# A change to a kernel

A Trainium2 kernel in raw Bass. Each change is traced through the code before it is run; then its result is given, and at the end why.

## The inputs

From the reference program:

~~~python
D_MODEL = 1024
BATCH = 1
SEQ = 256
DEPTH = 2
CHUNK = 64
N_MIXERS = 2
N_HEADS_A = 16
HEAD_DIM_A = D_MODEL // N_HEADS_A
LEFT_CHUNKS = 8
BAND = (LEFT_CHUNKS + 1) * CHUNK
REL_CLIP = 128
N_HEADS_B = 16
HEAD_DIM_B = D_MODEL // N_HEADS_B
SB_BLOCK = 128
D_FF = 2816
ALPHA = (2.0 * DEPTH) ** 0.25
BETA = (8.0 * DEPTH) ** -0.25
LN_EPS = 1e-5
N_A_LAYERS = (DEPTH + N_MIXERS - 1) // N_MIXERS
N_B_LAYERS = DEPTH // N_MIXERS
kernel_name = "hybrid_chunked_relbias_stickbreaking_macaron_deepnorm"
_drawn_inputs = setup_inputs
def setup_inputs(seed: int = 0) -> dict:
    key = jax.random.key(seed)
    ks = jax.random.split(key, 16)
    d_sc = D_MODEL ** -0.5
    f_sc = D_FF ** -0.5
    x = jax.random.normal(ks[0], (BATCH, SEQ, D_MODEL), jnp.float32)
    def qkv_weights(k, n):
        kq, kk, kv = jax.random.split(k, 3)
        wq = jax.random.normal(kq, (n, D_MODEL, D_MODEL), jnp.float32) * d_sc
        wk = jax.random.normal(kk, (n, D_MODEL, D_MODEL), jnp.float32) * d_sc
        wv = jax.random.normal(kv, (n, D_MODEL, D_MODEL), jnp.float32) * (d_sc * BETA)
        return jnp.concatenate([wq, wk, wv], axis=-1)
    w_qkv_a = qkv_weights(ks[1], N_A_LAYERS)
    w_o_a = jax.random.normal(ks[2], (N_A_LAYERS, D_MODEL, D_MODEL), jnp.float32) * (d_sc * BETA)
    rel_bias = jax.random.normal(ks[3], (2 * REL_CLIP + 1, N_HEADS_A), jnp.float32) * 0.5
    w_qkv_b = qkv_weights(ks[4], N_B_LAYERS)
    w_o_b = jax.random.normal(ks[5], (N_B_LAYERS, D_MODEL, D_MODEL), jnp.float32) * (d_sc * BETA)
    ffn_w_gate = jax.random.normal(ks[6], (DEPTH, 2, D_MODEL, D_FF), jnp.float32) * d_sc
    ffn_w_up = jax.random.normal(ks[7], (DEPTH, 2, D_MODEL, D_FF), jnp.float32) * d_sc
    ffn_w_down = jax.random.normal(ks[8], (DEPTH, 2, D_FF, D_MODEL), jnp.float32) * (f_sc * BETA)
    ln_g = 1.0 + 0.02 * jax.random.normal(ks[9], (DEPTH, 3, D_MODEL), jnp.float32)
    ln_b = 0.02 * jax.random.normal(ks[10], (DEPTH, 3, D_MODEL), jnp.float32)
    return {"x": x, "w_qkv_a": w_qkv_a, "w_o_a": w_o_a, "rel_bias": rel_bias,
            "w_qkv_b": w_qkv_b, "w_o_b": w_o_b, "ffn_w_gate": ffn_w_gate,
            "ffn_w_up": ffn_w_up, "ffn_w_down": ffn_w_down, "ln_g": ln_g, "ln_b": ln_b}
def setup_inputs(seed=0):
    import zlib
    import numpy as np
    out = dict(_drawn_inputs(seed))
    spreads = {}
    factors = {'rel_bias': 4.443}
    for name, (base, spread) in spreads.items():
        noise = np.random.default_rng([zlib.crc32(name.encode()), seed]).standard_normal(out[name].shape)
        drawn = base * np.exp(spread * noise) if base else spread * noise
        out[name] = __import__('jax').numpy.asarray(drawn.astype(out[name].dtype))
    for name, factor in factors.items():
        out[name] = (out[name] * factor).astype(out[name].dtype)
    return out
~~~

## The kernel

This version passes the check below. Parts that the changes do not touch are left out, as marked.

~~~python
from contextlib import ExitStack
import concourse.bass as bass
from concourse import mybir
F32 = mybir.dt.float32
F32R = mybir.dt.float32r
ALU = mybir.AluOpType
ACT = mybir.ActivationFunctionType
AX_X = mybir.AxisListType.X
P = 128
SEQ, D, FF, HEADS, HD = 256, 1024, 2816, 16, 64
DEPTH = 2
ROWS = SEQ // P
KD = D // P
KF = FF // P
HALF = D // 2
CHUNK_F = 256
CHUNKS = FF // CHUNK_F
CLIP = 128
ATT_CHUNK = 64
GROUP = 4
GROUPS = HEADS // GROUP
PAIRS = HEADS // 2
SCALE = HD ** -0.5
ALPHA = (2.0 * DEPTH) ** 0.25
EPS = 1e-5
MASKED = -1e30
EARLY = [(0, 0, 1), (0, 1, 2), (0, 2, 3), (0, 3, 4), (1, 0, 2), (1, 2, 4)]
WARM_UP = 10
FIRST_ROW = 2 * CHUNK_F + SEQ
FIRST_X = [(0, 1), (1, 2), (2, 3), (3, 4), (4, 6), (6, 8)]
TURN_BETWEEN = [(6, 0), (7, 1)]
TURN_BETWEEN_MIX = [(3, 0), (5, 1)]
HELD = 3
RAW = 4
SPLIT = 5
UNITS_FFN = 2 * CHUNKS + KF // 2
VPARTS = 2
UNITS_MIX = 2 * VPARTS + PAIRS + GROUPS
FFN_UNIT = [0, UNITS_FFN + UNITS_MIX, 2 * UNITS_FFN + UNITS_MIX, 3 * UNITS_FFN + 2 * UNITS_MIX]
MIX_UNIT = [UNITS_FFN, 3 * UNITS_FFN + UNITS_MIX]
UNITS = 4 * UNITS_FFN + 2 * UNITS_MIX
FFN_NORM = [0, 2, 3, 5]
MIX_NORM = [1, 4]
PIECES = [(0, 2), (2, 4), (4, 8)]
PARTS = len(PIECES)
NORMS = 3 * DEPTH
NORM_UNIT = [MIX_UNIT[0], FFN_UNIT[1], FFN_UNIT[2], MIX_UNIT[1], FFN_UNIT[3], UNITS]
NORM_SCALE = [(2 * ALPHA, 4 * EPS), (ALPHA, EPS), (2 * ALPHA, 4 * EPS)] * DEPTH
MIX_ORDER = [("v", 0, 0), ("v", 0, 1), ("qk", 0), ("v", 1, 0), ("qk", 1), ("v", 1, 1), ("qk", 2), ("qk", 3),
             ("qk", 4), ("qk", 5), ("o", 0), ("qk", 6), ("o", 1), ("qk", 7), ("o", 2), ("o", 3)]
RELEASED = [("v", 0, 0), ("v", 0, 1), ("qk", 0), ("qk", 1), ("qk", 2), ("qk", 3), ("qk", 4), ("v", 1, 0),
            ("qk", 5), ("v", 1, 1), ("qk", 6), ("qk", 7), ("o", 0), ("o", 1), ("o", 2), ("o", 3)]
FILL_FIRST = [("v", 0, (0, 1, 2, 3))]
FILL = [[("v", 0, (4, 5))], [("v", 0, (6, 7))], [("v", 1, (0, 1))], [("v", 1, (2, 3))], [("v", 1, (4, 5, 6, 7))],
        [("o", 0, 0, 0)], [("o", 1, 0, 0)],
        [("o", 0, 0, 1), ("o", 0, 1, 0), ("o", 0, 1, 1), ("o", 1, 0, 1), ("o", 2, 0, 0)]]
FILL_TURNED = [("o", 2, 0, 1)]
LAST_OUT = [("o", 1, 1, 0), ("o", 1, 1, 1), ("o", 2, 1, 0), ("o", 2, 1, 1), ("o", 3, 1, 0)]
V_COPIED = {1: 0, 4: 1}
FFN_SLOTS = [j % 4 for j in range(24)] + [4, 0, 1, 2, 3, 0, 4, 2, 3]
MIX_SLOTS = [0, 1, 4, 2, 3, 0, 4, 1, 3, 4, 1, 3, 2, 0, 3, 4]
SLOT = (FFN_SLOTS + MIX_SLOTS + FFN_SLOTS) * DEPTH
assert len(SLOT) == UNITS and len(FFN_SLOTS) == UNITS_FFN and len(MIX_SLOTS) == UNITS_MIX
assert sorted(RELEASED) == sorted(MIX_ORDER)
def mix_unit(m, *unit):
    return MIX_UNIT[m] + MIX_ORDER.index(unit)
def uses_done(n):
    for at in MIX_UNIT:
        if at <= n < at + UNITS_MIX:
            return at + RELEASED.index(MIX_ORDER[n - at]) + 1
    return n + 1
def former(n):
    return max((k for k in range(n) if SLOT[k] == SLOT[n]), default=None)
HI_EARLY = [7, 8, None, None, 12, 13, None, 16]
HI_LATE = [None, 9, 10, 11, None, 14, 15, 17]
LO_EARLY = [None, 8, None, None, 12, 13, None, 16]
LO_LATE = [7, 9, 10, 11, None, 14, 15, 17]
KEYS = 384
SPANS = [(256, 384), (0, 256)]
DIAG = 128
def build(nc, x_in, first_in, units, bias, ln_g, ln_b, table, out):
    with ExitStack() as ctx:
        def sb(name, shape, dt=F32):
            return ctx.enter_context(nc.sbuf_tensor(name, shape, dt))
        def sem(name):
            return ctx.enter_context(nc.semaphore(name))
# ... lines 87 to 93 left out
        hT_hi = sb("hT_hi", [P, KF, SEQ], F32R)
        hT_lo = sb("hT_lo", [P, KF, SEQ], F32R)
# ... lines 96 to 98 left out
        def in_hT(which, name, shape):
            size = 4 * shape[1] * shape[2]
            place[which] += size
            assert place[which] <= room[which]
            return nc.alloc_sbuf_tensor_at(name, shape, F32, offset=place[which] - size)
        first = nc.alloc_sbuf_tensor_at("first", [P, KD * FIRST_ROW], F32, offset=room[1] - 4 * KD * FIRST_ROW)
        qkT = [in_hT(0, f"qkT{p}", [P, 2, SEQ]) for p in range(2)]
        v = in_hT(0, "v", [P, ROWS, D])
        probs = [in_hT(1, f"probs{p}", [P, 2, KEYS]) for p in range(2)]
        stick = in_hT(1, "stick", [P, 2, KEYS])
        probsT = in_hT(1, "probsT", [P, 2, KEYS])
        gate_act = sb("gate_act", [P, ROWS, CHUNK_F])
        hidden = sb("hidden", [P, ROWS, CHUNK_F])
        both = sb("both", [P, 2, SEQ])
        hiddenT = sb("hiddenT", [P, SEQ])
        gain = sb("gain", [P, D])
        shift = sb("shift", [P, D])
        rel = [sb(f"rel{p}", [P, 2, 2 * P]) for p in range(2)]
        ident = sb("ident", [P, P])
        restart = sb("restart", [P, KEYS])
        stats = sb("stats", [P, 2, 6])
        mean_var = sb("mean_var", [P, 2])
        var_eps = sb("var_eps", [P, 1])
# ... lines 122 to 128 left out
        psum = ctx.enter_context(nc.psum_tensor("psum", [P, 8, 512], F32))
        GU = [[psum[:, 0, :], psum[:, 1, :]], [psum[:, 2, :], psum[:, 3, :]]]
        TILE = [psum[:, 2:4, :], psum[:, 0:2, :]]
        TURN = psum[:, 4, :]
        Y = [[psum[:, 5, :], psum[:, 6, :]], [psum[:, 7, :], psum[:, 3, :]]]
        def XT(piece):
            a, b = PIECES[piece]
            return psum[:, 4 + piece, 0:(b - a) * P]
        Y_MIX = [[psum[:, 7, :], psum[:, 2, :]], [psum[:, 3, :], psum[:, 1, :]]]
        QK = psum[:, 2:4, :]
        SCORES = [psum[:, 0:2, 0:KEYS], psum[:, 5:7, 0:KEYS]]
        HEADOUT = psum[:, 4, 0:SEQ]
        def V_ACC(part, r):
            return psum[:, r if part == 0 else 7, :]
        raw_loaded = [sem(f"raw_loaded{s}") for s in range(RAW)]
        hi_done, lo_done, unit_used = sem("hi_done"), sem("lo_done"), sem("unit_used")
        first_loaded = [sem(f"first_loaded{i}") for i in range(len(FIRST_X))]
        first_x_loaded = sem("first_x_loaded")
        early_hi, early_lo = sem("early_hi"), sem("early_lo")
        x_loaded = sem("x_loaded")
        norm_loaded = sem("norm_loaded")
# ... lines 150 to 164 left out
        probs_ready, probsT_psum, probsT_done = sem("probs_ready"), sem("probsT_psum"), sem("probsT_done")
        headout_done, headout_hi, headout_lo = sem("headout_done"), sem("headout_hi"), sem("headout_lo")
# ... lines 167 to 171 left out
        def as_gu(t):
            return t.rearrange("p (k n) -> p k n", k=KD // 2) if isinstance(t, bass.AP) else as_gu(t[:])
        def as_qkv(t):
            return t[:].rearrange("p (k n) -> p k n", k=KD)
        def as_rows(t):
            return t.rearrange("p (k n) -> p k n", k=2) if isinstance(t, bass.AP) else as_rows(t[:])
        def first_w(i):
            a, b = FIRST_X[i]
            return first[:, a * FIRST_ROW:a * FIRST_ROW + (b - a) * 2 * CHUNK_F].rearrange(
                "p (k n) -> p k n", k=b - a)
        def first_x(i):
            a, b = FIRST_X[i]
            return first[:, b * FIRST_ROW - (b - a) * SEQ:b * FIRST_ROW].rearrange("p (k n) -> p k n", k=b - a)
        def loads(n):
            return n // RAW + int(n % RAW >= 2)
        def steps(f, c, j):
            return c * 2 + (f * 2 * (CHUNKS - 1) + j + 1)
        def hT_count(f, c, j=1):
            return c * 2 + (f * (2 * CHUNKS - 1) + j + 1)
        def early_wait(eng, k, early, done):
            for i, (n, a, b) in enumerate(EARLY):
                if 4 * n + a == k and b < 4:
                    eng.wait_ge(early, sum(x[2] < 4 for x in EARLY[:i + 1]))
                elif 4 * n + a == k:
                    eng.wait_ge(done, n + 1)
        def wait_v(eng, m, part, r):
            if r == 0:
                eng.wait_ge(v_done, m * VPARTS + part + 1)
            else:
                eng.wait_ge(unit_used, uses_done(mix_unit(m, "v", part, 1)))
        @block.sync
        def _(sp):
            def slot_free(n):
                sp.wait_ge(lo_done, n - RAW + 1)
# ... lines 206 to 224 left out
            for r in range(ROWS):
                for half in range(2):
                    sp.wait_ge(x_ready, ((NORMS - 1) * ROWS + r) * PARTS + 2 + half)
                    rows, cols = slice(r * P, (r + 1) * P), slice(half * HALF, (half + 1) * HALF)
                    sp.dma_start(out[0, rows, cols], x[:, r, cols]).then_inc(stored, 16)
            sp.wait_ge(stored, 2 * 16 * ROWS)
        @block.tensor
        def _(pe):
            def unit_ready(n):
                pe.wait_ge(lo_done, n + 1)
            def transpose_x(t, r, pieces):
                for piece in pieces:
                    pe.wait_ge(x_ready, ((t - 1) * ROWS + r) * PARTS + piece + 1)
                    if r > 0:
                        pe.wait_ge(xT_lo_done, ROWS * PARTS * t + piece + 1)
                    a, b = PIECES[piece]
                    for k in range(a, b):
                        last = pe.transpose(XT(piece)[:, (k - a) * P:(k - a + 1) * P],
                                            x[:, r, k * P:(k + 1) * P], ident[:])
                    last.then_inc(xT_psum, 1)
            def xT_ready(t, r, k):
                for piece, (a, _) in enumerate(PIECES):
                    if a == k:
                        pe.wait_ge(xT_lo_done, (ROWS * t + r) * PARTS + piece + 1)
            def three(acc, st, mv, first, last):
                pe.matmul(acc, st[0], mv[0], start=first, stop=False)
                pe.matmul(acc, st[0], mv[1], start=False, stop=False)
                return pe.matmul(acc, st[1], mv[0], start=False, stop=last)
# ... lines 253 to 338 left out
            def ffn_matmul(f, t, finish):
# ... lines 340 to 342 left out
                else:
                    gate_up(0, 0, 0, n0, False, t, TURN_BETWEEN).then_inc(gu_done, 1)
                    transpose_x(t, 1, (2,))
                    gate_up(1, 0, 0, n0, True, t).then_inc(unit_used, 1)
                chunk_tiles(f, 1, 1, n0 + 2, (lambda: turn_hidden((f * CHUNKS + 1) * ROWS)) if f > 0 else None)
                with pe.Fori(1, CHUNKS // 2) as i:
# ... lines 349 to 362 left out
                for r in range(ROWS):
                    for half in range(2):
# ... lines 365 to 372 left out
                        if not (r == 1 and half == 1):
                            last.then_inc(y_done, 1)
            def v_block(m, part, r, ks, t=None, between=()):
                for k in ks:
                    kh, kk = divmod(k, 4)
                    n = mix_unit(m, "v", part, kh)
                    if r == 0 and kk == 0:
                        unit_ready(n)
                    if (part, r, k) == (1, 1, 0):
                        pe.wait_ge(v_copied, m * 4 + 3)
                    for at, piece in between:
                        if at == k:
                            transpose_x(t, 1, (piece,))
                    if t is not None:
                        xT_ready(t, r, k)
                    rows = slice(r * P, (r + 1) * P)
                    last = three(V_ACC(part, r), (xT_hi[:, k, rows], xT_lo[:, k, rows]),
                                 (as_gu(w_hi[SLOT[n]])[:, kk, :], as_gu(w_lo[SLOT[n]])[:, kk, :]),
                                 k == 0, k == KD - 1)
                    if r == 1 and kk == 3:
                        last.then_inc(unit_used, 1)
                    elif k == KD - 1:
                        last.then_inc(v_done, 1)
            def qk_block(m, pp):
                n = mix_unit(m, "qk", pp)
                hi, lo = as_qkv(w_hi[SLOT[n]]), as_qkv(w_lo[SLOT[n]])
                unit_ready(n)
                if pp > 0:
                    pe.wait_ge(qk_ready, m * PAIRS + pp)
                for k in range(KD):
                    for which in range(2):
                        pe.matmul(QK[:, which, :], hi[:, k, which * P:(which + 1) * P], xT[:, k, :, :],
                                  start=k == 0, stop=False)
                    for which in range(2):
                        last = pe.matmul(QK[:, which, 0:SEQ], lo[:, k, which * P:(which + 1) * P], xT[:, k, 0, :],
                                         start=False, stop=k == KD - 1)
                last.then_inc(unit_used, 1)
            def out_half(m, g, r, half, kks=(0, 1)):
                n = mix_unit(m, "o", g)
                if (r, half) == (0, 0):
                    unit_ready(n)
                if (g, r, half) == (0, 0, 0):
                    pe.wait_ge(v_copied, m * 4 + 4)
                if (g, r, half) == (0, 1, 1):
                    pe.wait_ge(probsT_done, (m + 1) * PAIRS - 1)
                last = half_block(r, half, g, n, GROUPS,
                                  lambda kk: pe.wait_ge(headout_lo, m * PAIRS + 2 * g + kk + 1), Y_MIX, kks)
                if kks == (0,):
                    return
                if (r, half) == (1, 1):
                    last.then_inc(unit_used, 1)
                elif g == GROUPS - 1:
                    last.then_inc(y_done, 1)
            def scores(m, pp):
                pe.wait_ge(qk_ready, m * PAIRS + pp + 1)
                if pp == 0:
                    pe.wait_ge(v_copied, m * 4 + 2)
                else:
                    pe.wait_ge(probsT_done, m * PAIRS + pp - 1)
                q, k = qkT[pp % 2][:, 0, :], qkT[pp % 2][:, 1, :]
                for r, (a, b) in enumerate(SPANS):
                    for h in range(2):
                        part = slice(h * HD, (h + 1) * HD)
                        last = pe.matmul(SCORES[pp % 2][:, h, a:b], q[part, r * P:(r + 1) * P], k[part, 0:b - a],
                                         start=True, stop=True)
                last.then_inc(scores_done, 1)
            def turn_probs(m, pp):
                pe.wait_ge(probs_ready, m * PAIRS + pp + 1)
                pr = probs[pp % 2]
                for h in range(2):
                    for to, at in ((0, 2 * P), (P, 0), (2 * P, P)):
                        last = pe.transpose(SCORES[pp % 2][:, h, to:to + P], pr[:, h, at:at + P], ident[:])
                last.then_inc(probsT_psum, 1)
            def head_out(m, pp):
                pe.wait_ge(probsT_done, m * PAIRS + pp + 1)
                if m * PAIRS + pp > 0:
                    pe.wait_ge(headout_lo, m * PAIRS + pp)
                if pp == GROUPS:
                    pe.wait_ge(v_copied, m * 4 + 4)
                for h in range(2):
                    acc = HEADOUT[h * HD:(h + 1) * HD, :]
                    cols = slice((2 * pp + h) * HD, (2 * pp + h + 1) * HD)
                    pe.matmul(acc, v[:, 0, cols], probsT[:, h, 0:2 * P], start=True, stop=False)
                    last = pe.matmul(acc[:, P:2 * P], v[:, 1, cols], probsT[:, h, 2 * P:3 * P],
                                     start=False, stop=True)
                last.then_inc(headout_done, 1)
            def fill(m, todo):
                if todo[0] == "v":
                    v_block(m, 1, todo[1], todo[2])
                else:
                    out_half(m, *todo[1:])
            def mixer_matmul(m, t, finish):
                v_block(m, 0, 0, range(KD), t, TURN_BETWEEN)
                transpose_x(t, 1, (2,))
                v_block(m, 0, 1, range(KD), t)
                qk_block(m, 0)
                for todo in FILL_FIRST:
                    fill(m, todo)
                scores(m, 0)
                for pp in range(PAIRS):
                    if pp + 1 < PAIRS:
                        qk_block(m, pp + 1)
                    for todo in FILL[pp]:
                        fill(m, todo)
                    if pp > 0:
                        head_out(m, pp - 1)
                    if pp + 1 < PAIRS:
                        scores(m, pp + 1)
                    turn_probs(m, pp)
                for todo in FILL_TURNED:
                    fill(m, todo)
                head_out(m, PAIRS - 1)
                for kk in range(2):
                    for half in range(2):
                        out_half(m, GROUPS - 1, 0, half, kks=(kk,))
                for todo in LAST_OUT:
                    fill(m, todo)
                finish((0, 1))
                out_half(m, GROUPS - 1, 1, 1)
                finish((2,))
            pe.wait_ge(zeroed, 1)
            for _ in range(WARM_UP):
# ... lines 495 to 503 left out
        def _(act):
            def load_table(function):
                act.activation(unread[:], power[:], function)
            def hi_part(n, raw_slot, count, slot, before):
                act.wait_ge(raw_loaded[raw_slot], count * 32)
                if before is not None:
                    act.wait_ge(unit_used, before)
                act.activation(w_hi[slot][:], raw[raw_slot][:], ACT.Copy).then_inc(hi_done, 1)
            def hi_unit(n):
                if n < UNITS:
                    before = former(n)
                    hi_part(n, n % RAW, loads(n), SLOT[n], None if before is None else uses_done(before))
            def hi_early(i):
                n, a, b = EARLY[i]
                act.wait_ge(first_loaded[i], 16)
                act.activation(as_gu(w_hi[n])[:, a:b, :], first_w(i),
                               ACT.Copy).then_inc(early_hi if b < 4 else hi_done, 1)
            def silu_first(f, r):
                if r == 0:
# ... lines 523 to 526 left out
            def hT_hi_first(f):
                act.wait_ge(hT_psum, f)
                act.activation(hT_hi[:, 0:2, :], TURN.rearrange("p (k n) -> p k n", k=2),
                               ACT.Copy).then_inc(hT_hi_done, 1)
            def small_copy(f, c, j):
                if j == 0:
                    act.wait_ge(gu_done, c + (f * CHUNKS + 1))
                else:
                    act.wait_ge(unit_used, c * 2 + (FFN_UNIT[f] + 2))
                act.activation(both[:], TILE[j][:, :, SEQ:], ACT.Copy).then_inc(small_copied, 1)
            def silu_tile(f, c, j):
                act.wait_ge(summed, steps(f, c, j))
                act.activation(gate_act[:, 0, :], both[:, 0, :], ACT.Silu).then_inc(silu_done, 1)
            def hT_hi_tile(f, c, j):
                act.wait_ge(hidden_done, c * 2 + (f * CHUNKS * ROWS + j + 1))
                act.activation(hT_hi[:, bass.ds(c * 2 + j, 1), :], hiddenT[:].rearrange("p (k n) -> p k n", k=1),
                               ACT.Copy).then_inc(hT_hi_done, 1)
            def xT_hi_part(t, r, pieces=range(PARTS)):
                for piece in pieces:
                    a, b = PIECES[piece]
                    act.wait_ge(xT_psum, (ROWS * (t - 1) + r) * PARTS + piece + 1)
                    act.activation(xT_hi[:, a:b, r * P:(r + 1) * P],
                                   XT(piece).rearrange("p (k n) -> p k n", n=P), ACT.Copy).then_inc(xT_hi_done, 1)
            def ffn_scalar(f, t):
                n0 = FFN_UNIT[f]
# ... lines 552 to 587 left out
                for d in range(3, KF // 2 + 2):
                    hi_unit(n0 + d)
            def copy_v(m, part, r):
                wait_v(act, m, part, r)
                act.activation(v[:, r, part * HALF:(part + 1) * HALF], V_ACC(part, r), ACT.Copy).then_inc(v_copied, 1)
            def qk_copy(m, pp):
                act.wait_ge(unit_used, uses_done(mix_unit(m, "qk", pp)))
                if m * PAIRS + pp > 0:
                    act.wait_ge(qk_ready, m * PAIRS + pp)
                act.activation(both[:], QK[:, :, SEQ:], ACT.Copy).then_inc(qk_copied, 1)
            def exps(m, pp):
                par = pp % 2
                for h in range(2):
                    for r, (a, b) in enumerate(SPANS):
                        j = 2 * h + r
                        act.wait_ge(biased_done, 4 * pp + j + 1)
                        act.activation(probs[par][:, h, a:b], probs[par][:, h, a:b], ACT.Exp,
                                       bias=neg_top[:, par, j:j + 1], scale=-1.0,
                                       accum_out=total[:, par, j:j + 1]).then_inc(exp_done, 1)
            def sigmoids(m, pp):
                act.wait_ge(scores_done, m * PAIRS + pp + 1)
                if pp >= 1:
                    act.wait_ge(probs_ready, m * PAIRS + pp)
                act.activation(stick[:], SCORES[pp % 2], ACT.Sigmoid, scale=-SCALE).then_inc(sigmoid_done, 1)
                if pp >= 2:
                    act.wait_ge(probsT_psum, m * PAIRS + pp - 1)
                act.activation(probs[pp % 2][:], SCORES[pp % 2], ACT.Sigmoid, scale=SCALE).then_inc(sigmoid_done, 1)
            def probsT_copy(m, pp):
                act.wait_ge(probsT_psum, m * PAIRS + pp + 1)
                if m * PAIRS + pp > 0:
                    act.wait_ge(headout_done, m * PAIRS + pp)
                act.activation(probsT[:], SCORES[pp % 2], ACT.Copy).then_inc(probsT_done, 1)
            def headout_hi_part(m, pp):
                act.wait_ge(headout_done, m * PAIRS + pp + 1)
                act.activation(hT_hi[:, pp, :], HEADOUT, ACT.Copy).then_inc(headout_hi, 1)
            def mixer_scalar(m, t):
                n0 = MIX_UNIT[m]
                weights = exps if m % 2 == 0 else sigmoids
                hi_unit(n0 + 2)
                xT_hi_part(t, 1)
                copy_v(m, 0, 0)
                hi_unit(n0 + 3)
                load_table(ACT.Exp if m % 2 == 0 else ACT.Sigmoid)
                copy_v(m, 0, 1)
                hi_unit(n0 + 4)
                hi_unit(n0 + 5)
                qk_copy(m, 0)
                hi_unit(n0 + 6)
                for pp in range(PAIRS):
                    if m % 2 == 0 and pp > 0:
                        probsT_copy(m, pp - 1)
                    weights(m, pp)
                    if m % 2 == 1 and pp > 0:
                        probsT_copy(m, pp - 1)
                    if HI_EARLY[pp]:
                        hi_unit(n0 + HI_EARLY[pp])
                    if pp + 1 < PAIRS:
                        qk_copy(m, pp + 1)
                    if HI_LATE[pp]:
                        hi_unit(n0 + HI_LATE[pp])
                    if pp in V_COPIED:
                        copy_v(m, 1, V_COPIED[pp])
                    if pp > 0:
                        headout_hi_part(m, pp - 1)
                probsT_copy(m, PAIRS - 1)
                headout_hi_part(m, PAIRS - 1)
                load_table(ACT.Silu)
            def xT_first(piece):
                a, b = FIRST_X[piece]
                if piece == 0:
                    act.wait_ge(first_x_loaded, 16)
                else:
                    act.wait_ge(first_loaded[piece], 16)
                act.activation(xT_hi[:, a:b, :], first_x(piece), ACT.Copy).then_inc(xT_hi_done, 1)
            act.dma_start(first[:, 2 * CHUNK_F:FIRST_ROW], first_in[0:P, 2 * CHUNK_F:]).then_inc(first_x_loaded, 16)
            act.wait_ge(const_ready, 1)
# ... lines 664 to 676 left out
        def _(dve):
            def lo_part(n, raw_slot, slot):
                dve.wait_ge(hi_done, n + 1)
                dve.tensor_tensor(w_lo[slot][:], raw[raw_slot][:], w_hi[slot][:], ALU.subtract).then_inc(lo_done, 1)
            def lo_unit(n):
                if n < UNITS:
                    lo_part(n, n % RAW, SLOT[n])
            def lo_early(i):
                n, a, b = EARLY[i]
                early_wait(dve, 4 * n + a, early_hi, hi_done)
                dve.tensor_tensor(as_gu(w_lo[n])[:, a:b, :], first_w(i), as_gu(w_hi[n])[:, a:b, :],
                                  ALU.subtract).then_inc(early_lo if b < 4 else lo_done, 1)
            def hidden_rows(f, r):
                dve.wait_ge(silu_done, f * CHUNKS * ROWS + r + 1)
                dve.tensor_tensor(hidden[:, r, :], GU[0][r][:, CHUNK_F:], gate_act[:, r, :],
                                  ALU.mult).then_inc(hidden_done, 1)
            def hT_lo_first(f):
                dve.wait_ge(hT_hi_done, hT_count(f, 0))
                dve.tensor_tensor(hT_lo[:, 0:2, :], TURN.rearrange("p (k n) -> p k n", k=2),
                                  hT_hi[:, 0:2, :], ALU.subtract).then_inc(hT_lo_done, 1)
            def add_small(f, c, j):
                dve.wait_ge(small_copied, steps(f, c, j))
                dve.tensor_tensor(both[:], TILE[j][:, :, 0:SEQ], both[:], ALU.add).then_inc(summed, 1)
            def hidden_tile(f, c, j):
                dve.wait_ge(silu_done, c * 2 + (f * CHUNKS * ROWS + j + 1))
                dve.tensor_tensor(hiddenT[:], both[:, 1, :], gate_act[:, 0, :], ALU.mult).then_inc(hidden_done, 1)
            def hT_lo_tile(f, c, j):
                dve.wait_ge(hT_hi_done, hT_count(f, c, j))
                at = bass.ds(c * 2 + j, 1)
                dve.tensor_tensor(hT_lo[:, at, :], hiddenT[:].rearrange("p (k n) -> p k n", k=1), hT_hi[:, at, :],
                                  ALU.subtract).then_inc(hT_lo_done, 1)
            def xT_lo_part(t, r, pieces=range(PARTS)):
                for piece in pieces:
# ... lines 710 to 712 left out
                    dve.tensor_tensor(xT_lo[dst], XT(piece).rearrange("p (k n) -> p k n", n=P), xT_hi[dst],
                                      ALU.subtract).then_inc(xT_lo_done, 1)
            def norm(l, r, split_too=False):
                scale, eps = NORM_SCALE[l]
                at = ROWS * l + r
                if at == 0:
                    dve.wait_ge(x_loaded, 16)
                halves = [slice(half * HALF, (half + 1) * HALF) for half in range(2)]
                for half, cols in enumerate(halves):
                    if r == 1 and half == 1:
                        dve.wait_ge(unit_used, NORM_UNIT[l])
                    else:
                        dve.wait_ge(y_done, 3 * l + 2 * r + half + 1)
                    dve.scalar_tensor_tensor(x[:, r, cols], x[:, r, cols], scale,
                                             (Y_MIX if l in MIX_NORM else Y)[r][half],
                                             ALU.mult, ALU.add).then_inc(resid_done, 1)
                    dve.wait_ge(resid_done, 2 * at + half + 1)
                    dve.bn_stats(stats[:, half, :], x[:, r, cols]).then_inc(stats_done, 1)
                    if split_too and half == (1 if l in MIX_NORM else 0):
                        xT_lo_part(l + 1, 0, (2,))
                dve.wait_ge(stats_done, 2 * at + 2)
                dve.bn_aggr(mean_var[:], stats[:].rearrange("p a b -> p (a b)")).then_inc(mean_done, 1)
                dve.wait_ge(mean_done, at + 1)
                dve.tensor_scalar(var_eps[:], mean_var[:, 1:2], eps, None, ALU.add).then_inc(eps_done, 1)
                dve.wait_ge(norm_loaded, 32 * (l + 1))
                pieces = [slice(a * P, b * P) for a, b in PIECES]
                def gained(piece):
                    cols = pieces[piece]
                    dve.scalar_tensor_tensor(x[:, r, cols], x[:, r, cols], mean_var[:, 0:1], gain[:, cols],
                                             ALU.subtract, ALU.mult).then_inc(gained_done, 1)
                def finished(piece):
                    cols = pieces[piece]
                    if piece == 0:
                        dve.wait_ge(rstd_done, at + 1)
                    dve.wait_ge(gained_done, PARTS * at + piece + 1)
                    dve.scalar_tensor_tensor(x[:, r, cols], x[:, r, cols], rstd[:, 0:1], shift[:, cols],
                                             ALU.mult, ALU.add).then_inc(x_ready, 1)
                gained(0)
                gained(1)
                finished(0)
                finished(1)
                gained(2)
                if split_too:
                    xT_lo_part(l + 1, r, (0,))
                finished(2)
                if split_too:
                    xT_lo_part(l + 1, r, (1, 2))
            def ffn_vector(f, t):
# ... lines 761 to 798 left out
                norm(FFN_NORM[f], 0)
            def soften(m, pp):
                par = pp % 2
                dve.wait_ge(scores_done, m * PAIRS + pp + 1)
                dve.wait_ge(rel_loaded[par], 32 * (pp // 2 + 1))
                if pp >= 2:
                    dve.wait_ge(probsT_psum, pp - 1)
                    dve.wait_ge(exp_done, 4 * (pp - 1))
                for h in range(2):
                    for r, (a, b) in enumerate(SPANS):
                        j = 2 * h + r
                        dve.tensor_tensor_reduce(probs[par][:, h, a:b], SCORES[par][:, h, a:b],
                                                 rel[par][:, h, 0:b - a][:, ::-1], -SCALE, 3.0e38, ALU.add, ALU.min,
                                                 neg_top[:, par, j:j + 1]).then_inc(biased_done, 1)
            def normalise(m, pp):
                par = pp % 2
                dve.wait_ge(exp_done, 4 * (pp + 1))
                dve.reciprocal(inv_total[:, par, :], total[:, par, :]).then_inc(inv_done, 1)
                dve.wait_ge(inv_done, pp + 1)
                for h in range(2):
                    for r, (a, b) in enumerate(SPANS):
                        j = 2 * h + r
                        last = dve.tensor_scalar(probs[par][:, h, a:b], probs[par][:, h, a:b],
                                                 inv_total[:, par, j:j + 1], None, ALU.mult)
                last.then_inc(probs_ready, 1)
# ... lines 824 to 828 left out
            def break_sticks(m, pp):
                dve.wait_ge(masked_done, 2 * pp + 2)
                dve.wait_ge(stick_done, 2 * pp + 2)
                dve.tensor_tensor(probs[pp % 2][:, :, 0:KEYS - 1], probs[pp % 2][:, :, 0:KEYS - 1],
                                  stick[:, :, 1:KEYS], ALU.mult).then_inc(probs_ready, 1)
            def qk_add(m, pp):
                dve.wait_ge(qk_copied, m * PAIRS + pp + 1)
                if pp >= 2:
                    dve.wait_ge(scores_done, m * PAIRS + pp - 1)
                dve.tensor_tensor(qkT[pp % 2][:], QK[:, :, 0:SEQ], both[:], ALU.add).then_inc(qk_ready, 1)
            def headout_lo_part(m, pp):
                dve.wait_ge(headout_hi, m * PAIRS + pp + 1)
                dve.tensor_tensor(hT_lo[:, pp, :], HEADOUT, hT_hi[:, pp, :],
                                  ALU.subtract).then_inc(headout_lo, 1)
            def mixer_vector(m, t):
                n0 = MIX_UNIT[m]
                norm(t - 1, 1, split_too=True)
                for n in range(n0 + 2, n0 + 6):
                    lo_unit(n)
                qk_add(m, 0)
                lo_unit(n0 + 6)
                for pp in range(PAIRS):
                    if m % 2 == 0:
                        soften(m, pp)
                        normalise(m, pp)
                    else:
                        sticks(m, pp)
                        break_sticks(m, pp)
                    if LO_EARLY[pp]:
                        lo_unit(n0 + LO_EARLY[pp])
                    if pp + 1 < PAIRS:
                        qk_add(m, pp + 1)
                        if LO_LATE[pp]:
                            lo_unit(n0 + LO_LATE[pp])
                    if pp > 0:
                        headout_lo_part(m, pp - 1)
                lo_unit(n0 + LO_LATE[PAIRS - 1])
                headout_lo_part(m, PAIRS - 1)
                norm(t, 0)
            def xT_first(piece):
                a, b = FIRST_X[piece]
                dve.wait_ge(xT_hi_done, piece + 1)
                dve.tensor_tensor(xT_lo[:, a:b, :], first_x(piece), xT_hi[:, a:b, :],
                                  ALU.subtract).then_inc(xT_lo_done, 1)
            dve.memset(hiddenT[:], 0.0).then_inc(zeroed, 1)
            for i in range(len(EARLY)):
                xT_first(i)
                lo_early(i)
            for m in range(DEPTH):
# ... lines 878 to 886 left out
        def _(pool):
            def load_norm(l):
                for dst, src in ((gain, ln_g), (shift, ln_b)):
                    row = src[l // 3, l % 3:l % 3 + 1, :]
                    pool.dma_start(dst[:], row.to_broadcast([P, D])).then_inc(norm_loaded, 16)
            def norm(l, r):
                at = ROWS * l + r
                pool.wait_ge(eps_done, at + 1)
                pool.tensor_tensor(rstd[:], var_eps[:], power[:], ALU.pow).then_inc(rstd_done, 1)
            def load_rel(pp):
# ... lines 897 to 922 left out
            for l in range(NORMS):
# ... lines 924 to 932 left out
                if l == 3:
                    for pp in range(PAIRS):
                        for k, (t, fill) in enumerate(((stick, 1.0), (probs[pp % 2], 0.0))):
                            pool.wait_ge(sigmoid_done, 2 * pp + k + 1)
                            d = t[:, :, DIAG:].rearrange("p h (b n) -> p h b n", b=2)
                            pool.affine_select(d, d, pattern=[[0, 2], [0, 2], [-1, P]], compare_op=ALU.is_gt,
                                               fill=fill, base=0, channel_multiplier=1).then_inc(masked_done, 1)
def kernel(x, w_qkv_a, w_o_a, rel_bias, w_qkv_b, w_o_b, ffn_w_gate, ffn_w_up, ffn_w_down, ln_g, ln_b):
    import numpy as np
    import concourse.bacc as bacc
    from concourse.bass_utils import run_bass_kernel_spmd
    def gate_up(f):
        w = np.stack([ffn_w_gate[f // 2, f % 2], ffn_w_up[f // 2, f % 2]])
        w = w.reshape(2, 2, KD // 2, P, CHUNKS, CHUNK_F)
        return w.transpose(4, 1, 3, 2, 0, 5).reshape(2 * CHUNKS, P, 2048)
    def rows(w):
        return w.reshape(-1, 2, P, D).transpose(0, 2, 1, 3).reshape(-1, P, 2048)
    def mixer(m):
        w, w_o = ((w_qkv_a, w_o_a), (w_qkv_b, w_o_b))[m]
        w = w[0].reshape(KD, P, 3, D)
        groups = rows(w_o[0])
        made = []
        for unit in MIX_ORDER:
            if unit[0] == "v":
                cols = slice(unit[1] * HALF, (unit[1] + 1) * HALF)
                made.append(w[4 * unit[2]:4 * unit[2] + 4, :, 2, cols].transpose(1, 0, 2).reshape(P, 2048))
            elif unit[0] == "qk":
                cols = slice(unit[1] * P, (unit[1] + 1) * P)
                made.append(w[:, :, 0:2, cols].transpose(1, 0, 2, 3).reshape(P, 2048))
            else:
                made.append(groups[unit[1]])
        return np.stack(made)
    def ffn(f):
        return np.concatenate([gate_up(f), rows(ffn_w_down[f // 2, f % 2])])
# ... lines 967 to 974 left out
    t = {name[3:]: nc.dram_tensor(name, a.shape, F32, kind="ExternalInput").ap() for name, a in arrays.items()}
    table = nc.dram_tensor("bias_by_distance", (HEADS, 3 * P), F32, kind="Internal").ap()
    out = nc.dram_tensor("out", (1, SEQ, D), F32, kind="ExternalOutput").ap()
# ... lines 978 to 980 left out
~~~

## The check

Each version is built for the chip and then run in the instruction-level simulator with its race detector on. The run must end, and the outputs must be finite and agree with the reference within bounds. A version can fail by a data race, a semaphore race, a deadlock, NaN or inf, wrong values, a read of memory that it has not written, or a refusal by the build. The simulator fills memory that was never written with NaN and refuses most reads of bytes that still belong to an earlier tile.

## Change 1, to the kernel above

~~~diff
--- before.py
+++ after.py
@@ -46,8 +46,11 @@
 NORMS = 3 * DEPTH
 NORM_UNIT = [MIX_UNIT[0], FFN_UNIT[1], FFN_UNIT[2], MIX_UNIT[1], FFN_UNIT[3], UNITS]
 NORM_SCALE = [(2 * ALPHA, 4 * EPS), (ALPHA, EPS), (2 * ALPHA, 4 * EPS)] * DEPTH
-MIX_ORDER = [("v", 0, 0), ("v", 0, 1), ("qk", 0), ("v", 1, 0), ("qk", 1), ("v", 1, 1), ("qk", 2), ("qk", 3),
-             ("qk", 4), ("qk", 5), ("o", 0), ("qk", 6), ("o", 1), ("qk", 7), ("o", 2), ("o", 3)]
+MIX_ORDERS = [
+    [("v", 0, 0), ("v", 0, 1), ("qk", 0), ("v", 1, 0), ("qk", 1), ("qk", 2), ("v", 1, 1), ("qk", 3),
+     ("qk", 4), ("qk", 5), ("qk", 6), ("qk", 7), ("o", 0), ("o", 1), ("o", 2), ("o", 3)],
+    [("v", 0, 0), ("v", 0, 1), ("qk", 0), ("v", 1, 0), ("qk", 1), ("v", 1, 1), ("qk", 2), ("qk", 3),
+     ("qk", 4), ("qk", 5), ("o", 0), ("qk", 6), ("o", 1), ("qk", 7), ("o", 2), ("o", 3)]]
 RELEASED = [("v", 0, 0), ("v", 0, 1), ("qk", 0), ("qk", 1), ("qk", 2), ("qk", 3), ("qk", 4), ("v", 1, 0),
             ("qk", 5), ("v", 1, 1), ("qk", 6), ("qk", 7), ("o", 0), ("o", 1), ("o", 2), ("o", 3)]
 FILL_FIRST = [("v", 0, (0, 1, 2, 3))]
@@ -55,19 +58,24 @@
         [("o", 0, 0, 0)], [("o", 1, 0, 0)],
         [("o", 0, 0, 1), ("o", 0, 1, 0), ("o", 0, 1, 1), ("o", 1, 0, 1), ("o", 2, 0, 0)]]
 FILL_TURNED = [("o", 2, 0, 1)]
+BEFORE_PAIRS = [[("v", 0, (0, 1))], [("v", 0, (2, 3))]]
+BETWEEN_QK = [[("v", 0, (4, 5, 6, 7))], [("v", 1, (3, 4))], [("o", 0, 0, 0)]]
+BEHIND_TURN = [[("v", 1, (0, 1, 2))], [("v", 1, (5, 6, 7))], [("o", 1, 0, 0)]]
+LAST_PAIRS = [[("o", 0, 0, 1), ("o", 0, 1, 0), ("o", 1, 0, 1), ("o", 2, 0, 0)], [("o", 2, 0, 1)], [("o", 0, 1, 1)]]
 LAST_OUT = [("o", 1, 1, 0), ("o", 1, 1, 1), ("o", 2, 1, 0), ("o", 2, 1, 1), ("o", 3, 1, 0)]
 V_COPIED = {1: 0, 4: 1}
 FFN_SLOTS = [j % 4 for j in range(24)] + [4, 0, 1, 2, 3, 0, 4, 2, 3]
-MIX_SLOTS = [0, 1, 4, 2, 3, 0, 4, 1, 3, 4, 1, 3, 2, 0, 3, 4]
-SLOT = (FFN_SLOTS + MIX_SLOTS + FFN_SLOTS) * DEPTH
-assert len(SLOT) == UNITS and len(FFN_SLOTS) == UNITS_FFN and len(MIX_SLOTS) == UNITS_MIX
-assert sorted(RELEASED) == sorted(MIX_ORDER)
+DOUBLE = (0,)
+MIX_SLOTS = [[0, 1, 4, 2, 3, 0, 3, 4, 1, 0, 4, 0, 1, 2, 3, 4], [0, 1, 4, 2, 3, 0, 4, 1, 3, 4, 1, 3, 2, 0, 3, 4]]
+SLOT = [slot for m in range(DEPTH) for part in (FFN_SLOTS, MIX_SLOTS[m], FFN_SLOTS) for slot in part]
+assert len(SLOT) == UNITS and len(FFN_SLOTS) == UNITS_FFN
+assert all(sorted(RELEASED) == sorted(order) and len(order) == UNITS_MIX for order in MIX_ORDERS)
 def mix_unit(m, *unit):
-    return MIX_UNIT[m] + MIX_ORDER.index(unit)
+    return MIX_UNIT[m] + MIX_ORDERS[m].index(unit)
 def uses_done(n):
-    for at in MIX_UNIT:
+    for m, at in enumerate(MIX_UNIT):
         if at <= n < at + UNITS_MIX:
-            return at + RELEASED.index(MIX_ORDER[n - at]) + 1
+            return at + RELEASED.index(MIX_ORDERS[m][n - at]) + 1
     return n + 1
 def former(n):
     return max((k for k in range(n) if SLOT[k] == SLOT[n]), default=None)
@@ -107,8 +115,11 @@
         probs = [in_hT(1, f"probs{p}", [P, 2, KEYS]) for p in range(2)]
         stick = in_hT(1, "stick", [P, 2, KEYS])
         probsT = in_hT(1, "probsT", [P, 2, KEYS])
+        gate_at = nc.sbuf_base
         gate_act = sb("gate_act", [P, ROWS, CHUNK_F])
         hidden = sb("hidden", [P, ROWS, CHUNK_F])
+        assert nc.sbuf_base - gate_at >= 4 * 2 * KEYS
+        probsT = [probsT, nc.alloc_sbuf_tensor_at("probsT1", [P, 2, KEYS], F32, offset=gate_at)]
         both = sb("both", [P, 2, SEQ])
         hiddenT = sb("hiddenT", [P, SEQ])
         gain = sb("gain", [P, D])
@@ -137,7 +148,7 @@
         Y_MIX = [[psum[:, 7, :], psum[:, 2, :]], [psum[:, 3, :], psum[:, 1, :]]]
         QK = psum[:, 2:4, :]
         SCORES = [psum[:, 0:2, 0:KEYS], psum[:, 5:7, 0:KEYS]]
-        HEADOUT = psum[:, 4, 0:SEQ]
+        HEADOUT = [psum[:, 4, p * SEQ:(p + 1) * SEQ] for p in range(2)]
         def V_ACC(part, r):
             return psum[:, r if part == 0 else 7, :]
         raw_loaded = [sem(f"raw_loaded{s}") for s in range(RAW)]
@@ -445,15 +456,15 @@
                 last.then_inc(probsT_psum, 1)
             def head_out(m, pp):
                 pe.wait_ge(probsT_done, m * PAIRS + pp + 1)
-                if m * PAIRS + pp > 0:
-                    pe.wait_ge(headout_lo, m * PAIRS + pp)
+                if m * PAIRS + pp > 1:
+                    pe.wait_ge(headout_lo, m * PAIRS + pp - 1)
                 if pp == GROUPS:
                     pe.wait_ge(v_copied, m * 4 + 4)
                 for h in range(2):
-                    acc = HEADOUT[h * HD:(h + 1) * HD, :]
+                    acc = HEADOUT[pp % 2][h * HD:(h + 1) * HD, :]
                     cols = slice((2 * pp + h) * HD, (2 * pp + h + 1) * HD)
-                    pe.matmul(acc, v[:, 0, cols], probsT[:, h, 0:2 * P], start=True, stop=False)
-                    last = pe.matmul(acc[:, P:2 * P], v[:, 1, cols], probsT[:, h, 2 * P:3 * P],
+                    pe.matmul(acc, v[:, 0, cols], probsT[pp % 2][:, h, 0:2 * P], start=True, stop=False)
+                    last = pe.matmul(acc[:, P:2 * P], v[:, 1, cols], probsT[pp % 2][:, h, 2 * P:3 * P],
                                      start=False, stop=True)
                 last.then_inc(headout_done, 1)
             def fill(m, todo):
@@ -461,10 +472,7 @@
                     v_block(m, 1, todo[1], todo[2])
                 else:
                     out_half(m, *todo[1:])
-            def mixer_matmul(m, t, finish):
-                v_block(m, 0, 0, range(KD), t, TURN_BETWEEN)
-                transpose_x(t, 1, (2,))
-                v_block(m, 0, 1, range(KD), t)
+            def pairs_by_one(m):
                 qk_block(m, 0)
                 for todo in FILL_FIRST:
                     fill(m, todo)
@@ -482,6 +490,41 @@
                 for todo in FILL_TURNED:
                     fill(m, todo)
                 head_out(m, PAIRS - 1)
+            def pairs_by_two(m):
+                for pp in range(2):
+                    qk_block(m, pp)
+                    for todo in BEFORE_PAIRS[pp]:
+                        fill(m, todo)
+                for pp in range(2):
+                    scores(m, pp)
+                for c in range(PAIRS // 2 - 1):
+                    qk_block(m, 2 * c + 2)
+                    for todo in BETWEEN_QK[c]:
+                        fill(m, todo)
+                    qk_block(m, 2 * c + 3)
+                    for pp in (2 * c, 2 * c + 1):
+                        turn_probs(m, pp)
+                    for todo in BEHIND_TURN[c]:
+                        fill(m, todo)
+                    for pp in (2 * c, 2 * c + 1):
+                        head_out(m, pp)
+                    for pp in (2 * c + 2, 2 * c + 3):
+                        scores(m, pp)
+                for todo in LAST_PAIRS[0]:
+                    fill(m, todo)
+                turn_probs(m, PAIRS - 2)
+                for todo in LAST_PAIRS[1]:
+                    fill(m, todo)
+                turn_probs(m, PAIRS - 1)
+                for todo in LAST_PAIRS[2]:
+                    fill(m, todo)
+                for pp in (PAIRS - 2, PAIRS - 1):
+                    head_out(m, pp)
+            def mixer_matmul(m, t, finish):
+                v_block(m, 0, 0, range(KD), t, TURN_BETWEEN)
+                transpose_x(t, 1, (2,))
+                v_block(m, 0, 1, range(KD), t)
+                (pairs_by_two if m in DOUBLE else pairs_by_one)(m)
                 for kk in range(2):
                     for half in range(2):
                         out_half(m, GROUPS - 1, 0, half, kks=(kk,))
@@ -614,21 +657,14 @@
                 act.activation(probs[pp % 2][:], SCORES[pp % 2], ACT.Sigmoid, scale=SCALE).then_inc(sigmoid_done, 1)
             def probsT_copy(m, pp):
                 act.wait_ge(probsT_psum, m * PAIRS + pp + 1)
-                if m * PAIRS + pp > 0:
-                    act.wait_ge(headout_done, m * PAIRS + pp)
-                act.activation(probsT[:], SCORES[pp % 2], ACT.Copy).then_inc(probsT_done, 1)
+                if m * PAIRS + pp > 1:
+                    act.wait_ge(headout_done, m * PAIRS + pp - 1)
+                act.activation(probsT[pp % 2][:], SCORES[pp % 2], ACT.Copy).then_inc(probsT_done, 1)
             def headout_hi_part(m, pp):
                 act.wait_ge(headout_done, m * PAIRS + pp + 1)
-                act.activation(hT_hi[:, pp, :], HEADOUT, ACT.Copy).then_inc(headout_hi, 1)
-            def mixer_scalar(m, t):
-                n0 = MIX_UNIT[m]
+                act.activation(hT_hi[:, pp, :], HEADOUT[pp % 2], ACT.Copy).then_inc(headout_hi, 1)
+            def weights_by_one(m, n0):
                 weights = exps if m % 2 == 0 else sigmoids
-                hi_unit(n0 + 2)
-                xT_hi_part(t, 1)
-                copy_v(m, 0, 0)
-                hi_unit(n0 + 3)
-                load_table(ACT.Exp if m % 2 == 0 else ACT.Sigmoid)
-                copy_v(m, 0, 1)
                 hi_unit(n0 + 4)
                 hi_unit(n0 + 5)
                 qk_copy(m, 0)
@@ -651,6 +687,64 @@
                         headout_hi_part(m, pp - 1)
                 probsT_copy(m, PAIRS - 1)
                 headout_hi_part(m, PAIRS - 1)
+            def weights_by_two(m, n0):
+                hi_unit(n0 + 4)
+                hi_unit(n0 + 5)
+                qk_copy(m, 0)
+                qk_copy(m, 1)
+                hi_unit(n0 + 6)
+                hi_unit(n0 + 7)
+                exps(m, 0)
+                qk_copy(m, 2)
+                exps(m, 1)
+                hi_unit(n0 + 8)
+                copy_v(m, 1, 0)
+                hi_unit(n0 + 9)
+                qk_copy(m, 3)
+                probsT_copy(m, 0)
+                probsT_copy(m, 1)
+                hi_unit(n0 + 10)
+                headout_hi_part(m, 0)
+                headout_hi_part(m, 1)
+                exps(m, 2)
+                qk_copy(m, 4)
+                exps(m, 3)
+                qk_copy(m, 5)
+                probsT_copy(m, 2)
+                probsT_copy(m, 3)
+                copy_v(m, 1, 1)
+                hi_unit(n0 + 11)
+                hi_unit(n0 + 12)
+                headout_hi_part(m, 2)
+                headout_hi_part(m, 3)
+                exps(m, 4)
+                qk_copy(m, 6)
+                exps(m, 5)
+                hi_unit(n0 + 13)
+                hi_unit(n0 + 14)
+                qk_copy(m, 7)
+                probsT_copy(m, 4)
+                probsT_copy(m, 5)
+                hi_unit(n0 + 15)
+                headout_hi_part(m, 4)
+                headout_hi_part(m, 5)
+                exps(m, 6)
+                exps(m, 7)
+                probsT_copy(m, 6)
+                probsT_copy(m, 7)
+                hi_unit(n0 + 16)
+                headout_hi_part(m, 6)
+                headout_hi_part(m, 7)
+                hi_unit(n0 + 17)
+            def mixer_scalar(m, t):
+                n0 = MIX_UNIT[m]
+                hi_unit(n0 + 2)
+                xT_hi_part(t, 1)
+                copy_v(m, 0, 0)
+                hi_unit(n0 + 3)
+                load_table(ACT.Exp if m % 2 == 0 else ACT.Sigmoid)
+                copy_v(m, 0, 1)
+                (weights_by_two if m in DOUBLE else weights_by_one)(m, n0)
                 load_table(ACT.Silu)
             def xT_first(piece):
                 a, b = FIRST_X[piece]
@@ -838,13 +932,9 @@
                 dve.tensor_tensor(qkT[pp % 2][:], QK[:, :, 0:SEQ], both[:], ALU.add).then_inc(qk_ready, 1)
             def headout_lo_part(m, pp):
                 dve.wait_ge(headout_hi, m * PAIRS + pp + 1)
-                dve.tensor_tensor(hT_lo[:, pp, :], HEADOUT, hT_hi[:, pp, :],
+                dve.tensor_tensor(hT_lo[:, pp, :], HEADOUT[pp % 2], hT_hi[:, pp, :],
                                   ALU.subtract).then_inc(headout_lo, 1)
-            def mixer_vector(m, t):
-                n0 = MIX_UNIT[m]
-                norm(t - 1, 1, split_too=True)
-                for n in range(n0 + 2, n0 + 6):
-                    lo_unit(n)
+            def pairs_by_one(m, n0):
                 qk_add(m, 0)
                 lo_unit(n0 + 6)
                 for pp in range(PAIRS):
@@ -864,7 +954,59 @@
                         headout_lo_part(m, pp - 1)
                 lo_unit(n0 + LO_LATE[PAIRS - 1])
                 headout_lo_part(m, PAIRS - 1)
+            def pairs_by_two(m, n0):
+                qk_add(m, 0)
+                qk_add(m, 1)
+                lo_unit(n0 + 6)
+                soften(m, 0)
+                soften(m, 1)
+                lo_unit(n0 + 7)
+                qk_add(m, 2)
+                normalise(m, 0)
+                normalise(m, 1)
+                lo_unit(n0 + 8)
+                lo_unit(n0 + 9)
+                qk_add(m, 3)
+                lo_unit(n0 + 10)
+                headout_lo_part(m, 0)
+                headout_lo_part(m, 1)
+                soften(m, 2)
+                soften(m, 3)
+                qk_add(m, 4)
+                normalise(m, 2)
+                normalise(m, 3)
+                qk_add(m, 5)
+                lo_unit(n0 + 11)
+                lo_unit(n0 + 12)
+                headout_lo_part(m, 2)
+                headout_lo_part(m, 3)
+                soften(m, 4)
+                soften(m, 5)
+                qk_add(m, 6)
+                normalise(m, 4)
+                normalise(m, 5)
+                lo_unit(n0 + 13)
+                qk_add(m, 7)
+                lo_unit(n0 + 14)
+                soften(m, 6)
+                headout_lo_part(m, 4)
+                headout_lo_part(m, 5)
+                soften(m, 7)
+                normalise(m, 6)
+                normalise(m, 7)
+                lo_unit(n0 + 15)
+                headout_lo_part(m, 6)
+                headout_lo_part(m, 7)
+                lo_unit(n0 + 16)
+            def mixer_vector(m, t):
+                n0 = MIX_UNIT[m]
+                norm(t - 1, 1, split_too=True)
+                for n in range(n0 + 2, n0 + 6):
+                    lo_unit(n)
+                (pairs_by_two if m in DOUBLE else pairs_by_one)(m, n0)
                 norm(t, 0)
+                if m in DOUBLE:
+                    lo_unit(n0 + 17)
             def xT_first(piece):
                 a, b = FIRST_X[piece]
                 dve.wait_ge(xT_hi_done, piece + 1)
@@ -952,7 +1094,7 @@
         w = w[0].reshape(KD, P, 3, D)
         groups = rows(w_o[0])
         made = []
-        for unit in MIX_ORDER:
+        for unit in MIX_ORDERS[m]:
             if unit[0] == "v":
                 cols = slice(unit[1] * HALF, (unit[1] + 1) * HALF)
                 made.append(w[4 * unit[2]:4 * unit[2] + 4, :, 2, cols].transpose(1, 0, 2).reshape(P, 2048))
~~~

### Trace

1. Hunks in order.
   - `MIX_ORDERS` gives mixer 0 its own unit order, and `MIX_SLOTS` and `SLOT` become per mixer. `mix_unit`, `uses_done` and the host packing follow.
   - `BEFORE_PAIRS`, `BETWEEN_QK`, `BEHIND_TURN` and `LAST_PAIRS` list tensor work for mixer 0.
   - `probsT` becomes two buffers, the second laid over `gate_act`/`hidden`.
   - `HEADOUT` becomes two column halves of PSUM bank 4.
   - `head_out`, `probsT_copy`, `headout_hi_part` and `headout_lo_part` index by parity, and two waits become one pair looser.
   - `pairs_by_two` (tensor and vector) and `weights_by_two` (scalar) serve m=0. Mixer 1 keeps the by-one loops.

2. Space for `probsT1`. `gate_act` is 2·256·4 = 2048 B and `hidden` another 2048 B. The tensor needs 2·384·4 = 3072 B, so it fits in 4096. FFN users are earlier or later. Later, ACT cannot reach `load_table(ACT.Silu)` before `headout_hi_part(m, 7)`, which waits for `headout_done` 8, so head 7 has read `probsT[1]`. DVE reaches `hidden` only after `headout_lo_part(m, 7)`. This aliasing closes.

3. Does the tensor release order match `RELEASED`? Tensor order for m=0 is v00, v01, qk0, qk1, qk2, qk3, qk4, then v part 1 row 1 k=3 (releases v10), qk5, k=7 behind turn 3 (releases v11), qk6, qk7. Then `("o", 0, 1, 1)` releases o0, and `LAST_OUT` and the tail release o1, o2, o3. That equals `RELEASED`, so the `unit_used` counts 1..16 mean what `uses_done` says.

4. Slots for m=0: units 5..17 have formers 0, 4, 2, 1, 5, 7, 9, 8, 3, 6, 10, 11, 12, needing counts 1, 4, 3, 2, 5, 6, 9, 7, 8, 10, 11, 12, 13. `hi_part` waits for each. Unit 6 (slot 3) waits for qk1, already required by `qk_copy(m, 1)`. Unit 14 needs v11, which `copy_v(m, 1, 1)` has awaited. Unit 17 needs o0, and `("o", 0, 1, 1)` precedes head 6 on the tensor queue. No overwrite is found.

5. Can the first trip deadlock? Tensor: qk0, v, qk1, v, scores 0 and 1, qk2, v k=4..7 (unit 6), qk3 (unit 7, `qk_ready` 3). DVE: adds 0 and 1, lo6, soften 0 and 1, lo7, add 2. ACT: copies 0 and 1, hi6, hi7, exps 0, copy 2, exps 1. Add 2 needs qk2, which precedes qk3, so there is no cycle. `lo_unit(n0 + 10)` needs hi10, behind `probsT_copy` 0 and 1, which need turns 0 and 1, which need normalise 0 and 1, both earlier on DVE.

6. Middle trip: soften 2 and 3 need scores 2 and 3, issued after heads 0 and 1; these need only `probsT_done` 1 and 2. Add 4 needs copy 4, behind exps 2, which needs soften 2. Turn 2 follows qk5 (`qk_ready` 5). `copy_v(m, 1, 1)` comes after `probsT_copy` 3, and the tensor queue reaches k=7 after turn 3. It progresses.

7. Last trip: soften 6 sits before `headout_lo_part(m, 4)`. Scores 6 follows head 5, whose wait is `headout_lo` ≥ 4, met by heads 0..3. `("o", 2, 0, 0)` needs `headout_lo` 6, supplied without any LAST_PAIRS work. `lo_unit(n0 + 17)` behind `norm(t, 0)` waits for row 0's `y_done`, which needs unit 15 only. No cycle shows.

8. Reuse of SBUF and scores. `scores` pp=2 waits for `probsT_done` 1, so banks 0,1 have been copied. `qk_add` 2 waits for `scores_done` 1. `soften` 2 waits for `probsT_psum` 1 and `exp_done` 4. `probsT_copy` 2 waits for `headout_done` 1, and copy 3 for 2. For m=1, pp=0 the count is 7, covering head 6, the last reader of `probsT[0]`. These byte reuses are closed. The refills of `rel` lie in left-out `load_rel` lines and cannot be checked.

9. Output banks. `o(0,0,0)` takes bank 7 after `v_copied` 4. Banks 2 and 3 start after scores 7, whose `qk_ready` 8 ends the last QK read. Bank 1 waits for `probsT_done` 7. The body of `half_block` is left out, but the order per bank is g=0,1,2,3.

10. Now `HEADOUT = [psum[:, 4, p * SEQ:(p + 1) * SEQ] for p in range(2)]`: 256 fp32 columns are 1 KiB, so both halves sit in one 2 KiB bank. Does `start=True` of head 1 harm head 0? It clears bits, not data, and head 0's accumulation is complete by then. Values survive.

11. What orders head 1's write of bank 4 against the read of head 0's half? For pp=1, `if m * PAIRS + pp > 1` is false, so head 1 waits only for `probsT_done` ≥ 2. ACT reads `HEADOUT[0]` after `headout_done` ≥ 1, the increment of head 0 alone. ACT's program order puts that read after `probsT_copy` 1 and `hi_unit(n0 + 10)`, but nothing makes it follow head 1's completion or head 1 follow it. The Trainium skill's PSUM page says that TensorE and ScalarE or VectorE on one bank and quadrant collide even at disjoint columns, and that guards must be by bank.

12. Is it general? Head 3 waits for `headout_lo` ≥ 2, heads 0 and 1 only, so ACT's read of head 2 stays unordered with it. In mixer 1, head pp waits for `headout_lo` of pp-2, while DVE may still be in `headout_lo_part(m, pp - 1)`. `probsT_done` orders it behind ACT's hi read, not behind DVE's lo read. The old wait `headout_lo ≥ m * PAIRS + pp` serialised the bank; the new one does not. The intervening `hi_unit` makes actual overlap in mixer 0 less likely, yet supplies no ordering edge.

13. Elsewhere the printed code keeps simultaneous users on different banks: `XT(piece)` uses 4, 5 and 6 for pieces, `SCORES` uses 0,1 and 5,6, and QK is handed over by `qk_copied` and `qk_ready`. Bank 4 is the exception introduced here.

14. Weighing: slots, releases, aliasing and queue progress close. The surviving fault is the shared bank 4 without an order between tensor writes and scalar or vector reads, expected first around heads 0 and 1 of mixer 0. Byte ranges are disjoint, so a purely byte-based check would let it through; that is the main doubt. The forecast is a PSUM bank conflict reported as a data race.

Verdict before the run: it fails with a data race (chance of passing: 42 in 100).

### Result

The version failed with a data race.

~~~text
PsumBankConflict: PSUM bank conflict (core 0): Activation READ(psum) and the earlier PE WRITE(psum) both use PSUM bank 4, partitions 0-31, and nothing orders them: the earlier instruction is PE instruction #1229 and engine Activation is only synchronized with PE instructions through #1227.
Prior Instruction I-1524 :  PE Matmult out=[dt.float32@psum_set+2432:[[4096, 64], [1, 128]]] in=[dt.float32@probsT1_57_set+256:[[768, 128], [1, 128]], dt.float32@v_52_set+1152:[[2048, 128], [1, 64]]] start_tensor_calc=False stop_tensor_calc=True tile_size=(128, 64) tile_position=(0, 0) 
Current Instruction I-4935 : ACT Activation wait:S[headout_done]>=1 out=[dt.float32r@hT_hi_set:[[5632, 128], [1, 256]]] in=[dt.float32@psum_set+2048:[[4096, 128], [1, 256]], 0, 1, 0] func=ActivationFunctionType.Copy  update:S[headout_hi]++1
~~~

## Trying a fix

Step 11 found it: element 2432 is bank 4, columns 384–511, and `v` offset 1152 with `probsT1` identifies head 1, h=0, PE #1229. ACT reads head 0 at 2048 after `headout_done` 1, synchronized through #1227. Step 12 names the loosened `headout_lo` wait and mixer 1.

~~~diff
--- before.py
+++ after.py
@@ -457,6 +457,6 @@
             def head_out(m, pp):
                 pe.wait_ge(probsT_done, m * PAIRS + pp + 1)
-                if m * PAIRS + pp > 1:
-                    pe.wait_ge(headout_lo, m * PAIRS + pp - 1)
+                if m * PAIRS + pp > 0:
+                    pe.wait_ge(headout_lo, m * PAIRS + pp)
                 if pp == GROUPS:
                     pe.wait_ge(v_copied, m * 4 + 4)
@@ -989,7 +989,7 @@
                 qk_add(m, 7)
                 lo_unit(n0 + 14)
-                soften(m, 6)
                 headout_lo_part(m, 4)
                 headout_lo_part(m, 5)
+                soften(m, 6)
                 soften(m, 7)
                 normalise(m, 6)
~~~

Each head now follows both reads of the previous one, in both mixers, while paired queues and two `probsT` buffers remain. Restoring the wait alone would deadlock: head 5 needs lo 4, behind soften 6, whose scores follow head 5. The move breaks that cycle. Heads 1, 3 and 7 need only earlier units and turns. Left-out `rel` refills and a fault hidden behind this one remain risks; a pass is likely. Chance of passing: 85 in 100.

The patched version passed the check.

The run confirms the two edits together; neither was tested alone, and the patched version was not run on a chip. The patch cures the fault in both mixers. It gives up the overlap that the second `HEADOUT` half offered: each head again follows both reads of the one before, though `probsT` keeps two buffers.

## Why change 1 failed

The deciding rule is the Trainium skill's PSUM page: guard PSUM by bank × quadrant, not by address. Before the change, `head_out` protected these lines with its wait for `headout_lo` ≥ `m * PAIRS + pp`.

On a chip, accesses that coincided would raise `PSUM_COLLISION` and corrupt the read, even at disjoint columns. How often they would overlap is not run.

The trace in hindsight. The forecast was right. Step 11 decided it, with the exact pair the message names.

Two steps are false in part. Step 7 says row 0's `y_done` "needs unit 15 only". It also needs `headout_lo` 8, from `2 * g + kk + 1` with g = 3 and kk = 1, and units 12 to 14 accumulated before. The no-cycle conclusion survives, since `headout_lo_part(m, 7)` precedes `norm(t, 0)` on DVE.

Step 12's sentence on mixer 1 is too general: it does not hold for head 6. `FILL[7]` puts `("o", 2, 0, 0)` before that head on the tensor queue, and the wait that it hands to the left-out `half_block` is for `headout_lo` ≥ `m * PAIRS + 6`, which counts the lo read of head 5.

Step 14's doubt is settled: for these two instructions, on different engines, the checker works by PSUM bank, not by bytes.

Step 12's further pairs, head 3 in mixer 0 and DVE's lo read in mixer 1, are likely faults that the message does not name. The patched version has neither. Step 7's order of soften 6 before `headout_lo_part(m, 4)` was free of a cycle only under the loosened wait.

Step 2 leaned on unseen FFN lines, and step 9 on `half_block`; step 12's remark on likelihood was a guess.

To carry over. When a PSUM accumulator is double-buffered, check whether both buffers share a bank and a 32-partition quadrant: if so, a wait loosened by one turn leaves the matmul into one half unordered with the ScalarE or VectorE read of the other, unless another wait orders them, even though the columns are disjoint.
